# A change to a kernel

A Trainium2 kernel in raw Bass. Each change is traced through the code before it is run; then its result is given, and at the end why.

## The inputs

From the reference program:

~~~python
D_MODEL = 2048
BATCH = 1
SEQ = 256
DEPTH = 2
DEC_BATCH = 8
DEC_SEQ = 16
PAST_LEN = 512
CHUNK = 64
N_MIXERS = 2
N_SB_LAYERS = (DEPTH + 1) // 2
N_POOL_LAYERS = DEPTH // 2
N_HEADS = 16
HEAD_DIM = D_MODEL // N_HEADS
Q_BLOCK = 128
POOL_WINDOWS = (2, 4, 8, 16)
N_POOL_GROUPS = len(POOL_WINDOWS)
POOL_GROUP = D_MODEL // N_POOL_GROUPS
POOL_STATE = max(POOL_WINDOWS) - 1
D_FF = -(-8 * D_MODEL // (3 * 256)) * 256
N_MOD = 6
EPS = 1e-6
kernel_name = 'stickbreak_pool_streaming_encoder_step'
_drawn_inputs = setup_inputs
def setup_inputs(seed: int = 0) -> dict:
    key = jax.random.key(seed)
    ks = jax.random.split(key, 24)
    f32 = jnp.float32
    nrm = lambda k, shape, s: jax.random.normal(k, shape, f32) * s
    return {
        'x_prompt': nrm(ks[0], (BATCH, SEQ, D_MODEL), 1.0),
        'x_sample': nrm(ks[1], (DEC_BATCH, DEC_SEQ, D_MODEL), 1.0),
        'c_prompt': nrm(ks[2], (BATCH, D_MODEL), 1.0),
        'c_sample': nrm(ks[3], (DEC_BATCH, D_MODEL), 1.0),
        'cache_k': nrm(ks[4], (N_SB_LAYERS, DEC_BATCH, PAST_LEN, N_HEADS, HEAD_DIM), 1.0),
        'cache_v': nrm(ks[5], (N_SB_LAYERS, DEC_BATCH, PAST_LEN, N_HEADS, HEAD_DIM), 1.0),
        'state_pool': nrm(ks[6], (N_POOL_LAYERS, DEC_BATCH, POOL_STATE, D_MODEL), 1.0),
        'w_ada': nrm(ks[7], (DEPTH, D_MODEL, N_MOD * D_MODEL), 0.5 * D_MODEL ** -0.5),
        'b_ada': nrm(ks[8], (DEPTH, N_MOD * D_MODEL), 0.01),
        'g_mix': 1.0 + nrm(ks[9], (DEPTH, D_MODEL), 0.01),
        'g_ffn': 1.0 + nrm(ks[10], (DEPTH, D_MODEL), 0.01),
        'w_qkv': nrm(ks[11], (N_SB_LAYERS, D_MODEL, 3 * D_MODEL), D_MODEL ** -0.5),
        'g_q': 1.0 + nrm(ks[12], (N_SB_LAYERS, HEAD_DIM), 0.01),
        'g_k': 1.0 + nrm(ks[13], (N_SB_LAYERS, HEAD_DIM), 0.01),
        'w_o': nrm(ks[14], (N_SB_LAYERS, D_MODEL, D_MODEL), D_MODEL ** -0.5),
        'w_pool': nrm(ks[15], (N_POOL_LAYERS, N_POOL_GROUPS, POOL_GROUP, POOL_GROUP), POOL_GROUP ** -0.5),
        'pool_scale': 1.0 + nrm(ks[16], (N_POOL_LAYERS, D_MODEL), 0.1),
        'w_gate': nrm(ks[17], (DEPTH, D_MODEL, D_FF), D_MODEL ** -0.5),
        'w_up': nrm(ks[18], (DEPTH, D_MODEL, D_FF), D_MODEL ** -0.5),
        'w_down': nrm(ks[19], (DEPTH, D_FF, D_MODEL), D_FF ** -0.5),
    }
def setup_inputs(seed=0):
    import zlib
    import numpy as np
    out = dict(_drawn_inputs(seed))
    spreads = {}
    factors = {'b_ada': 3.338, 'g_mix': 5.613, 'g_ffn': 8.0, 'g_q': 8.0, 'g_k': 5.506}
    for name, (base, spread) in spreads.items():
        noise = np.random.default_rng([zlib.crc32(name.encode()), seed]).standard_normal(out[name].shape)
        drawn = base * np.exp(spread * noise) if base else spread * noise
        out[name] = __import__('jax').numpy.asarray(drawn.astype(out[name].dtype))
    for name, factor in factors.items():
        out[name] = (out[name] * factor).astype(out[name].dtype)
    return out
~~~

## The kernel

This version passes the check below. Parts that the changes do not touch are left out, as marked.

~~~python
from contextlib import ExitStack, contextmanager
import numpy as np
import concourse.bass as bass
from concourse import mybir
f32 = mybir.dt.float32
f32r = mybir.dt.float32r
bf16 = mybir.dt.bfloat16
ACT = mybir.ActivationFunctionType
ALU = mybir.AluOpType
AX = mybir.AxisListType
ds = bass.ds
P = 128
D = 2048
KT = D // P
NH, HD = 16, 128
PROMPT, STREAMS, STEP = 256, 8, 16
SAMPLE = STREAMS * STEP
TOK = PROMPT + SAMPLE
# ... lines 19 to 21 left out
FF = 5632
CHUNKS = FF // 512
NC = 1 + STREAMS
NMOD = 6
MODT = NMOD * D // P
# ... lines 27 to 33 left out
W_O = 2 * (3 * HG - EARLY)
W_FFN0 = W_O + 8
W_POOL = W_FFN0 + 5 * CHUNKS
W_FFN1 = W_POOL + 1
FIRST = (0, 4, 1, 5, 2, 6, 3, 7)
ADA_QKV = len(FIRST)
ADA_O = ADA_QKV + 3 * HG - EARLY
ADA_FFN = ADA_O + 4
ADA_POOL = ADA_FFN + 2 * CHUNKS
ADA_END = NMOD * 2 * D // 512
R_O, R_FFN0, R_POOL = 0, 4, 4 + 4 * CHUNKS
R_FFN1 = R_POOL + 4
# ... lines 46 to 49 left out
class Tally:
    def __init__(self, sem):
        self.sem, self.base, self.n, self.i = sem, 0, 0, None
    def mark(self, instruction):
        instruction.then_inc(self.sem, 1)
        self.n += 1
# ... lines 56 to 69 left out
def encoder_step(nc, x_prompt, x_sample, c_prompt, c_sample, cache_k, cache_v, state_pool,
# ... lines 71 to 75 left out
    with ctx:
        sem_of = {}
        def sem(name):
            sem_of[name] = ctx.enter_context(nc.semaphore(name))
            return sem_of[name]
# ... lines 81 to 83 left out
        def at(offset, name, shape, dt=f32):
            return nc.alloc_sbuf_tensor_at(name, shape, dt, offset=arena_start + offset)
# ... lines 86 to 91 left out
        h_hi, H0 = nxt("h_hi", [P, KT, TOK], f32r)
        h_lo, _ = nxt("h_lo", [P, KT, TOK], f32r)
# ... lines 94 to 96 left out
        act_f, R2 = nxt("act_f", [P, 4, TOK])
        act_hi, _ = nxt("act_hi", [P, 4, TOK], f32r)
        act_lo, _ = nxt("act_lo", [P, 4, TOK], f32r)
        modT, _ = nxt("modT", [P, 2, MODT, NC])
        par, _ = nxt("par", [P, 2 * MODT + 5 * KT])
        coef, _ = nxt("coef", [P, KT, NC])
# ... lines 103 to 105 left out
        ones, _ = nxt("ones", [P, P])
# ... lines 107 to 113 left out
        rsb, _ = nxt("rsb", [P, TOK])
# ... lines 115 to 122 left out
        w_mid = at(R1 + 32768, "w_mid", [P, 4, 4, 512])
        c_rest = at(H0 + 42496, "c_rest", [P, KT, NC])
        xrow = at(H0, "xrow", [P, TT, D])
        crow = at(H0 + 24576, "crow", [NC, D])
        csil = at(H0 + 32768, "csil", [NC, D])
# ... lines 128 to 134 stand in the diff
        sum_a = at(R2 + 4160, "sum_a", [P, 2, EXT])
        sum_b = at(R2 + 8320, "sum_b", [P, 2, EXT])
        urow = at(R2 + 12480, "urow", [P, 2, 256])
        hrow = at(R2 + 14528, "hrow", [STREAMS * STATE, 2, 256])
        u_dense = at(R2 + 16576, "u_dense", [P, 2, SAMPLE])
# ... lines 140 to 152 left out
        bank = ctx.enter_context(nc.psum_tensor("bank", [P, 8, 512], f32))
        early_loaded = [sem(f"early_loaded{s}") for s in range(EARLY)]
        early_hi, early_lo, early_used = sem("early_hi"), sem("early_lo"), sem("early_used")
        ada_loaded, ada_used = [sem(f"ada_loaded{s}") for s in range(4)], sem("ada_used")
# ... lines 157 to 159 left out
        hi_ready, lo_ready, sub_used = sem("hi_ready"), sem("lo_ready"), sem("sub_used")
# ... lines 161 to 164 left out
        cT_done, c_ready, parT_done, par_ready = sem("cT_done"), sem("c_ready"), sem("parT_done"), sem("par_ready")
        top_rest = sem("top_rest")
# ... lines 167 to 173 stand in the diff
        qk_taken, qk_ready, v_taken = sem("qk_taken"), sem("qk_ready"), sem("v_taken")
        stored = [sem("stored_qv"), sem("stored_k")]
# ... lines 176 to 187 left out
        residual_taken = sem("residual_taken")
# ... lines 189 to 197 left out
        def quads(t, k0, n=4):
            v = t[:, k0:k0 + n, :]
            return v[:, :, 0:PROMPT], v[:, :, PROMPT:TOK].rearrange("p k (b t) -> p k b t", b=STREAMS)
        def per_stream(m, n=4):
            return m[:, :, 1:NC].unsqueeze(3).to_broadcast([P, n, STREAMS, STEP])
# ... lines 203 to 213 left out
        def norm_plan(n):
            layer, ffn = n // 2, n % 2
# ... lines 216 to 220 left out
        def other_half(i):
# ... lines 222 to 231 stand in the diff
            def load(W, s, src):
                sp.wait_ge(lo_ready, 4 * W + s - 3)
                sp.dma_start(raw[:, s], src).then_inc(raw_loaded[s], 16)
            def load_first(i, j):
                if i:
                    sp.wait_ge(ada_used, 4 * i + j - 3)
# ... lines 238 to 366 left out
        def _(pool):
            step = Tally(pool_step)
# ... lines 369 to 418 left out
        def _(act):
            step = Tally(act_step)
# ... lines 421 to 425 left out
            def hi(W, subs):
                for s in subs:
                    act.wait_ge(raw_loaded[s], 16 * W + 16)
                    free(W, s)
                    act.activation(w_hi[:, s], raw[:, s], ACT.Copy).then_inc(hi_ready, 1)
            def top(W, subs):
                for s in subs:
                    act.wait_ge(raw_loaded[s], 16 * W + 16)
                    free(W, s)
                    act.activation(w_top[:, s, 0], raw[:, s], ACT.Copy).then_inc(hi_ready, 1)
            def mixed(W, n):
                W, s = unit(W, n)
                if n % 2:
                    top(W, [s])
                else:
                    hi(W, [s])
            def dense(W, n):
                W, s = unit(W, n)
                hi(W, [s])
            def mod_out(used, a, acc_bank, done=sub_used):
                act.wait_ge(done, used)
                if not isinstance(a, int) or a:
                    act.wait_ge(ada_t, a)
                act.activation(mod[:], bank[:, acc_bank, :], ACT.Copy).then_inc(mod_ready, 1)
            def early(d):
                s = d % EARLY
                act.wait_ge(early_loaded[s], 16 * (d // EARLY + 1))
# ... lines 453 to 484 stand in the diff
                src = x_prompt[0, t * P:(t + 1) * P] if t < 2 else x_sample.rearrange("b t n -> (b t) n")
# ... lines 486 to 488 left out
            for i, g in enumerate((g_mix, g_ffn)):
                for l in range(2):
                    r = KT * (2 * i + l)
                    act.dma_start(prow[r:r + KT, 2], g[l].rearrange("(a n) -> a n", n=P)).then_inc(par_loaded, 16)
            act.dma_start(prow[4 * KT:5 * KT, 2], pool_scale[0].rearrange("(a n) -> a n", n=P)).then_inc(par_loaded, 16)
            for i, g in enumerate((g_q, g_k)):
                act.dma_start(gqk[:, i], g[0:1, :].to_broadcast([P, HD])).then_inc(gqk_loaded, 16)
# ... lines 496 to 498 left out
            for t in range(TT):
                if t >= 2:
                    act.wait_ge(row_summed, t - 1)
                act.activation(row_sq[:, t % 2], xrow[:, t], ACT.Square).then_inc(row_squared, 1)
            mod_out(4, 0, 6, ada_used)
            for i in range(1, 12, 2):
                t, q = i // 4, i % 4
                act.wait_ge(xT_done, i + 1)
                act.activation(x[:, 4 * q:4 * q + 4, t * P:(t + 1) * P],
                               bank[:, i % 6].rearrange("p (k c) -> p k c", k=4), ACT.Copy).then_inc(xT_act, 1)
# ... lines 509 to 520 stand in the diff
                else:
                    act.wait_ge(sub_used, 8 * (n - EARLY) + 7)
            def square_heads(n):
# ... lines 524 to 527 left out
                act.activation(sq[:], bank[:, qkv_half(n):qkv_half(n) + 3, :], ACT.Square).then_inc(qksq_ready, 1)
            def values_out(n):
# ... lines 530 to 532 left out
                act.activation(qkv_out[:, 0], bank[:, qkv_half(n):qkv_half(n) + 3, :], ACT.Copy).then_inc(v_taken, 1)
# ... lines 534 to 579 left out
            with loop(act, 0, HG, {step: 8}) as g:
# ... lines 581 to 628 left out
                act.activation(h_hi[:, ds(g * 4, 4), PROMPT:TOK], o_f[:], ACT.Copy).then_inc(ofhi_ready, 1)
            act.wait_ge(o_split, HG + 1)
            for n in range(4):
# ... lines 632 to 653 stand in the diff
                mixed(W, 10); mod_out(4 * W + 8, a, 3); mixed(W, 11)
                for n in range(12, 16):
                    mixed(W, n)
                dense(W, 16); dense(W, 17)
                for m in range(4):
# ... lines 659 to 666 stand in the diff
                gate_out(4 * W + 4)
                dense(W, 7)
                for n in range(8, 11):
                    dense(W, n)
                for m in range(4):
                    acts_hi(c, m)
                dense(W, 11)
                if not last:
                    for n in range(12, 16):
# ... lines 676 to 683 stand in the diff
                act.dma_start(hrow[:, j % 2], hist_rows[:, 256 * j:256 * j + 256]).then_inc(hist_loaded[j % 2], 16)
            load_hist(0)
            load_hist(1)
            for j in range(8):
                act.wait_ge(hist_done, j + 1)
                hist = ext_views(ext)[2]
                act.wait_ge(xr_ready, XR[2] + j + 1)
                act.activation(hist, bank[:, 1, 0:240].rearrange("p (k b t) -> p k b t", k=2, b=STREAMS),
                               ACT.Copy).then_inc(hist_taken, 1)
# ... lines 693 to 696 left out
                act.wait_ge(hs_ready, XR[2] + j + 1)
                act.activation(u_dense[:].rearrange("p k (b t) -> p k b t", b=STREAMS), ext_views(ext)[1], ACT.Copy).then_inc(u_ready, 1)
# ... lines 699 to 703 left out
                act.activation(urow[:], bank[:, 0, :].rearrange("p (t n) -> p t n", t=2), ACT.Copy).then_inc(uT_taken, 1)
                act.wait_ge(dif_ready, j + 1)
                dif = (sum_b, sum_a, sum_b, sum_a)[j // 2]
                act.activation(h_hi[:, 2 * j:2 * j + 2, :], dif[:, :, 0:TOK], ACT.Copy).then_inc(difhi_ready, 1)
# ... lines 708 to 715 stand in the diff
            for i in range(1, 12, 2):
                t, q = i % TT, i // TT
                act.wait_ge(yT_done, i + 1)
                act.activation(yrow[:, t, q * 512:(q + 1) * 512], bank[:, i % 6], ACT.Copy).then_inc(y_act, 1)
        @block.vector
        def _(dve):
            step = Tally(dve_step)
            def own():
                dve.wait_ge(dve_step, step.value())
            def lo(W, subs):
                for s in subs:
                    dve.wait_ge(hi_ready, 4 * W + s + 1)
                    dve.tensor_tensor(w_lo[:, s], raw[:, s], w_hi[:, s].bitcast(f32), ALU.subtract).then_inc(lo_ready, 1)
            def mid(W, s):
                dve.wait_ge(hi_ready, 4 * W + s + 1)
                dve.tensor_tensor(w_mid[:, s], raw[:, s], w_top[:, s, 0], ALU.subtract).then_inc(lo_ready, 1)
                dve.wait_ge(lo_ready, 4 * W + s + 1)
                dve.tensor_tensor(w_top[:, s, 1], w_mid[:, s], mid_top(s), ALU.subtract).then_inc(top_rest, 1)
            def mixed(W, n):
                W, s = unit(W, n)
                if n % 2:
                    mid(W, s)
                else:
                    lo(W, [s])
            def dense(W, n):
                W, s = unit(W, n)
                lo(W, [s])
            def mod_in(a, t_bank, part=None):
# ... lines 744 to 746 left out
                dve.tensor_tensor(modA[:, m, :],
                                  bank[:, t_bank, 0:4 * NC].rearrange("p (k c) -> p k c", k=4),
                                  bias, ALU.add).then_inc(ada_done, 1)
            def norm_coef(n, k0=0, tiles=KT):
                scale, _, gain, layer = norm_plan(n)
                dve.wait_ge(ada_done, (k0 // 2 + 2, ADA_O + 2, ADA_POOL, ADA_END)[n])
# ... lines 753 to 792 stand in the diff
                step.mark(dve.tensor_tensor(tmp_s[:].rearrange("p k (b t) -> p k b t", b=STREAMS),
                                            ps[:, :, PROMPT:TOK].rearrange("p k (b t) -> p k b t", b=STREAMS),
                                            per_stream(mod), ALU.mult))
                for k in range(4):
                    xv = x[:, m0 + k, 0:PROMPT]
# ... lines 798 to 800 left out
                dve.tensor_tensor(xs, xs, tmp_s[:], ALU.add).then_inc(residual_taken, 1)
            ADD = 5
            def c_pieces():
                dve.tensor_copy(c32[:, :, 0:NC], c_cols).then_inc(c32_ready, 1)
                dve.wait_ge(c32_ready, 2)
                dve.tensor_tensor(c_rest[:], c_cols, c32[:, :, 0:NC], ALU.subtract).then_inc(c32_ready, 1)
# ... lines 807 to 809 left out
                dve.tensor_tensor(c32[:, :, 2 * NC:3 * NC], c_rest[:], c32[:, :, NC:2 * NC], ALU.subtract).then_inc(c32_ready, 1)
            def early(d):
                s = d % EARLY
                dve.wait_ge(early_hi, d + 1)
                dve.tensor_tensor(w_lo[:, s], early_raw[:, s], w_hi[:, s].bitcast(f32), ALU.subtract).then_inc(early_lo, 1)
            dve.memset(c_all[:, KT * NC:], 0.0).then_inc(c_ready, 1)
# ... lines 816 to 831 left out
            dve.tensor_scalar(row_sum[:, 0:TT], row_sum[:, 0:TT], 1.0 / D, EPS, ALU.mult, ALU.add).then_inc(row_summed, 1)
            dve.wait_ge(parT_done, 1)
            dve.tensor_copy(par[:], bank[:, 7, 0:2 * MODT + 5 * KT]).then_inc(par_ready, 1)
# ... lines 835 to 842 left out
            for t in range(TT):
                dve.tensor_scalar(diag[:, t], ident[:], row_sum[:, t:t + 1], None, ALU.mult).then_inc(diag_ready, 1)
# ... lines 845 to 849 left out
            for g in range(4):
                i = 2 * g
                if g:
                    mod_in(i, 7, FIRST[i]); early(i)
# ... lines 854 to 861 stand in the diff
            dve.wait_ge(gqk_loaded, 32)
# ... lines 863 to 866 left out
            def head_vars(n):
# ... lines 868 to 871 left out
                dve.tensor_scalar(r, r, 1.0 / HD, EPS, ALU.mult, ALU.add).then_inc(qkvar_ready, 1)
            def head_gain(n):
# ... lines 874 to 878 left out
                dve.tensor_tensor(out, ps, gain, ALU.mult).then_inc(qk_taken, 1)
            def head_scale(n):
                r, _, out = head_views(n)
                count = 2 * (n // 3) + n % 3 + 1
                dve.wait_ge(qkrs_ready, count)
# ... lines 884 to 916 left out
            with loop(dve, 0, HG, {step: 8}) as g:
# ... lines 918 to 995 left out
                dve.tensor_tensor(o_f[:], o_f[:], o_new[:], ALU.add).then_inc(of_ready, 1)
                dve.wait_ge(ofhi_ready, g + 1)
                k = ds(g * 4, 4)
                dve.tensor_tensor(h_lo[:, k, PROMPT:TOK], o_f[:], h_hi[:, k, PROMPT:TOK].bitcast(f32), ALU.subtract).then_inc(o_split, 1)
            own()
            for n in range(4):
                mixed(W_O, n)
            for i in range(4):
                W = W_O + 2 * i
# ... lines 1005 to 1011 stand in the diff
                dve.wait_ge(sub_used, 4 * W + 7)
                if i:
                    dve.wait_ge(residual_taken, i)
                add_quad(4 * (i % 2), 4 * i, 0, GATE1)
                if i < 3:
# ... lines 1017 to 1024 stand in the diff
                    if m < 3:
                        dve.wait_ge(up_tile, 3 * c + m + 1)
                    else:
                        dve.wait_ge(sub_used, used)
                    dve.tensor_tensor(act_f[:, m], act_f[:, m], bank[:, m, 0:TOK], ALU.mult).then_inc(act_f_ready, 1)
            def down_add(used, s, r, layer):
# ... lines 1031 to 1037 stand in the diff
                for n in range(12, 16):
                    mixed(W, n)
                dense(W, 16); dense(W, 17)
                times_up(c, 4 * W + 15)
                dense(W, 18)
                mod_in(a + 1, 3)
                dense(W, 19)
# ... lines 1045 to 1051 stand in the diff
                times_up(c, 4 * W + 8)
                dense(W, 11)
                for s in range(4):
                    if not last:
                        dense(W, 12 + s)
# ... lines 1057 to 1067 stand in the diff
                add_quad(4, 4 * s, 1, GATE1)
            u_p, u_s, _ = ext_views(ext)
            def mixer_input(j):
                own()
# ... lines 1072 to 1075 left out
                if j == 0:
                    step.mark(dve.memset(ext[:, :, 0:STATE], 0.0))
# ... lines 1078 to 1091 stand in the diff
                    dve.wait_ge(dif_split, j)
                src, span = ext, 1
# ... lines 1094 to 1107 left out
                dve.tensor_tensor(d_p[:, :, 0:16], d_p[:, :, 0:16], u_p[:, :, 0:16], ALU.subtract).then_inc(dif_ready, 1)
                if j < 7:
                    mixer_input(j + 1)
                if j % 2:
# ... lines 1112 to 1122 stand in the diff
            for i in range(0, 12, 2):
                t, q = i % TT, i // TT
# ... lines 1125 to 1127 left out
        def _(pe):
# ... lines 1129 to 1132 left out
            def ada_block(i, acc_bank, first=False):
                if not first:
                    pe.wait_ge(mod_ready, i if i < ADA_QKV else ADA_POOL + i - ADA_QKV)
                for j in range(4):
# ... lines 1137 to 1141 left out
                    last.then_inc(ada_used, 1)
            def ada_sub(W, n, a, j, acc_bank):
# ... lines 1144 to 1153 left out
                last.then_inc(sub_used, 1)
            def ada_turn(a, t_bank, weights=fold3):
                pe.wait_ge(mod_ready, a + 1)
                if not isinstance(a, int) or a:
                    pe.wait_ge(ada_done, a)
                for t in range(4):
# ... lines 1160 to 1174 stand in the diff
                                       act_h[:, k0 + k, :], act_l[:, k0 + k, :], start and k == 0, stop and k == 3)
                last.then_inc(sub_used, 1)
            def tile_features(W, n, m, b0, act_h, act_l, k0, start, stop):
# ... lines 1178 to 1184 left out
            def to_tokens(W, n, b0, j):
                W, s = unit(W, n)
                pe.wait_ge(lo_ready, 4 * W + s + 1)
                pe.wait_ge(h_ready, j + 1)
# ... lines 1189 to 1227 left out
            def early(d, turn=None):
                s, j = d % EARLY, d // EARLY
                pe.wait_ge(early_lo, d + 1)
                pe.wait_ge(h_ready, j + 1)
                for k in range(4):
                    if k == 2 and turn is not None:
                        ada_turn(turn, 7, fold)
                    kt = 4 * j + k
                    for t in range(TT):
                        cols = slice(t * P, (t + 1) * P)
                        out = bank[:, 3 * s + t, :]
                        pe.matmul(out, h_hi[:, kt, cols], w_hi[:, s, k], start=(kt == 0), stop=False)
                        pe.matmul(out, h_hi[:, kt, cols], w_lo[:, s, k], start=False, stop=False)
                        last = pe.matmul(out, h_lo[:, kt, cols], w_hi[:, s, k], start=False, stop=(kt == KT - 1))
                last.then_inc(early_used, 1)
# ... lines 1243 to 1374 left out
            for i in range(4):
                W, a = W_O + 2 * i, ADA_O + i
                b0 = 4 * (i % 2)
                for j in range(4):
                    if i and j == 0:
# ... lines 1380 to 1384 left out
                        last.then_inc(sub_used, 1)
                        pe.wait_ge(residual_taken, i)
# ... lines 1387 to 1392 left out
            def up_tail(W, n):
                for m in range(4):
                    last = tile_features(W, n, m, 0, h_hi, h_lo, 12, False, True)
                    last.then_inc(up_tile if m < 3 else sub_used, 1)
            def down_rest(W, n, r):
                for s in range(1, 4):
                    if s >= 2:
                        pe.wait_ge(residual_taken, r + s - 1)
                    to_features(W, n + s, down_bank(s), act_hi, act_lo, 0, True, True)
# ... lines 1402 to 1409 stand in the diff
                for m in range(4):
                    if m == 3:
                        pe.wait_ge(mod_ready, a + 1)
                    last = tile_features(W, 8, m, 0, h_hi, h_lo, 0, True, False)
                last.then_inc(sub_used, 1)
                pe.wait_ge(gate_taken, c + 1)
                ada_turn(a, 4)
                ada_sub(W, 9, a + 1, 0, 7)
                for j in (1, 2):
                    to_features(W, 8 + 2 * j, 0, h_hi, h_lo, 4 * j, False, False)
                    ada_sub(W, 9 + 2 * j, a + 1, j, 7)
                up_tail(W, 14)
                ada_sub(W, 15, a + 1, 3, 7)
                w, s = unit(W, 16)
                pe.wait_ge(lo_ready, 4 * w + s + 1)
                pe.wait_ge(ada_done, a + 1)
                for k in range(4):
                    pe.wait_ge(act_ready, 4 * c + k + 1)
                    for m in range(3):
                        cols = slice(m * P, (m + 1) * P)
                        product(bank[:, 4 + m, 0:TOK], w_hi[:, s, k, cols], w_lo[:, s, k, cols],
                                act_hi[:, k, :], act_lo[:, k, :], k == 0, k == 3)
                ada_turn(a + 1, 3)
                last = tile_features(W, 16, 3, 4, act_hi, act_lo, 0, True, True)
                last.then_inc(sub_used, 1)
                pe.wait_ge(ada_done, a + 2)
                down_rest(W, 16, r)
# ... lines 1437 to 1444 stand in the diff
                up_tail(W, 7)
# ... lines 1446 to 1448 left out
                for k in range(4):
                    pe.wait_ge(act_ready, 4 * c + k + 1)
                    for m in range(4):
                        cols = slice(m * P, (m + 1) * P)
                        last = product(bank[:, 4 + m, 0:TOK], w_hi[:, s, k, cols], w_lo[:, s, k, cols],
                                       act_hi[:, k, :], act_lo[:, k, :], k == 0, k == 3)
                last.then_inc(sub_used, 1)
# ... lines 1456 to 1462 stand in the diff
                pe.wait_ge(hist_loaded[j % 2], 16 * (j // 2 + 1))
# ... lines 1464 to 1468 left out
            def map_group(s):
                pe.wait_ge(dif_split, 2 * s + 2)
                if s:
                    pe.wait_ge(residual_taken, R_POOL + s)
# ... lines 1473 to 1475 left out
            for j in range(8):
# ... lines 1477 to 1487 left out
                elif j:
                    ada_block(ADA_QKV + j // 2, 2)
# ... lines 1490 to 1496 stand in the diff
            for i in range(12):
                t, q = i % TT, i // TT
                if i == 0:
                    pe.wait_ge(residual_taken, R_END)
# ... lines 1501 to 1525 left out
~~~

## The check

Each version is built for the chip and then run in the instruction-level simulator with its race detector on. The run must end, and the outputs must be finite and agree with the reference within bounds. A version can fail by a data race, a semaphore race, a deadlock, NaN or inf, wrong values, a read of memory that it has not written, or a refusal by the build. The simulator fills memory that was never written with NaN and refuses most reads of bytes that still belong to an earlier tile.

## Change 1, to the kernel above

~~~diff
--- before.py
+++ after.py
@@ -128,7 +128,8 @@
         prow = at(H0 + 40960, "prow", [96, 3, P])
         yrow = at(H0, "yrow", [P, TT, D])
         nbuf = at(R2, "nbuf", [P, 2, 4, TOK])
-        sq_sum = at(R2 + 12288, "sq_sum", [P, 4, TOK])
+        sq_rows = at(H0, "sq_rows", [P, KT, TOK])
+        sq_early = at(H0 + KT * TOK * 4, "sq_early", [P, TOK])
         sq = at(R2, "sq", [P, TT, 512])
         qkv_out = at(R2 + 6144, "qkv_out", [P, 2, TT, 512])
         ext = at(R2, "ext", [P, 2, EXT])
@@ -167,7 +168,7 @@
         c32_ready = sem("c32_ready")
         mod_ready, ada_t, ada_done = sem("mod_ready"), sem("ada_t"), sem("ada_done")
         sq_ready, quad_summed, sq_used = sem("sq_ready"), sem("quad_summed"), sem("sq_used")
-        var_ready, std_ready = sem("var_ready"), sem("std_ready")
+        var_ready, std_ready, half_ready = sem("var_ready"), sem("std_ready"), sem("half_ready")
         xr_ready, hs_ready, hhi_ready, h_ready = sem("xr_ready"), sem("hs_ready"), sem("hhi_ready"), sem("h_ready")
         dve_step, act_step = sem("dve_step"), sem("act_step")
         qksq_ready, qkvar_ready, qkrs_ready = sem("qksq_ready"), sem("qkvar_ready"), sem("qkrs_ready")
@@ -222,10 +223,13 @@
             return 4 * (1 - i % 2)
         def qkv_half(n):
             return 3 * (n % 2)
-        BETWEEN_1 = [[], [2], [3], []]
-        BETWEEN_3 = [[0], [1], [2], [3]]
-        XR, HR = (0, 4, 8, 16), (0, 4, 8, 8)
-        STAT_BANK = (None, 2, 4, 4)
+        BETWEEN = (None, ([], [2], [3], []), None, ([], [2], [3], []))
+        XR, HH, HR = (0, 4, 9, 17), (0, 4, 9, 9), (0, 4, 8, 8)
+        STAT_BANK = (None, 2, 4, 1)
+        def squares(n, g):
+            return sq_rows[:, 4 * g:4 * g + 4] if n == 3 else nbuf[:, g % 2 if n == 1 else 0]
+        def early_sum(n):
+            return sq_early if n == 3 else rsb
         block = ctx.enter_context(nc.Block())
         @block.sync
         def _(sp):
@@ -453,32 +457,33 @@
                 if d >= EARLY:
                     act.wait_ge(early_used, d - EARLY + 1)
                 act.activation(w_hi[:, s], early_raw[:, s], ACT.Copy).then_inc(early_hi, 1)
-            def norm_stats(n):
-                for g in range(4):
-                    act.wait_ge(residual_taken, (R_FFN0, R_POOL, R_FFN1)[n - 1] - 3 + g)
-                    if n >= 2:
-                        act.wait_ge(sub_used, 4 * (W_POOL, W_FFN1)[n - 2])
-                    if g >= 2:
-                        act.wait_ge(quad_summed, 4 * (n - 1) + g - 1)
-                    act.activation(nbuf[:, g % 2], x[:, 4 * g:4 * g + 4, :], ACT.Square).then_inc(sq_ready, 1)
+            def square(n, g):
+                act.wait_ge(residual_taken, (R_FFN0, R_POOL, R_FFN1)[n - 1] - 3 + g)
+                reuse = {1: 2, 2: 1}.get(n)
+                if reuse and g >= reuse:
+                    act.wait_ge(quad_summed, 4 * (n - 1) + g + 1 - reuse)
+                act.activation(squares(n, g), x[:, 4 * g:4 * g + 4, :], ACT.Square).then_inc(sq_ready, 1)
+            def root(n):
                 act.wait_ge(var_ready, n)
                 act.activation(rsb[:], rsb[:], ACT.Sqrt).then_inc(std_ready, 1)
-            def norm_apply(n, W, between):
-                for g in range(4):
-                    for s in between[g]:
+            def norm_apply(n, W):
+                for f in range(2):
+                    norm_tiles(n, 2 * f, 2, f + 1)
+                for g in range(1, 4):
+                    for s in BETWEEN[n][g]:
                         (mixed if n == 1 else dense)(W, s)
-                    norm_quad(n, g)
-            def norm_quad(n, g):
+                    norm_tiles(n, 4 * g, 4, g + 2)
+            def norm_tiles(n, m0, tiles, count):
                 _, shift, _, layer = norm_plan(n)
-                act.wait_ge(xr_ready, XR[n] + g + 1)
-                for k in range(4):
-                    v = nbuf[:, g % 2, k, 0:PROMPT]
-                    m = 4 * g + k
+                act.wait_ge(xr_ready, XR[n] + count)
+                nb = nbuf[:, m0 // 4 % 2, m0 % 4:m0 % 4 + tiles]
+                for k in range(tiles):
+                    m, v = m0 + k, nb[:, k, 0:PROMPT]
                     step.mark(act.activation(v, v, ACT.Identity, bias=modT[:, layer, shift + m, 0:1],
                                              scale=coef[:, m, 0:1]))
                 act.wait_ge(act_step, step.value())
-                act.wait_ge(hs_ready, XR[n] + g + 1)
-                act.activation(h_hi[:, 4 * g:4 * g + 4, :], nbuf[:, g % 2], ACT.Copy).then_inc(hhi_ready, 1)
+                act.wait_ge(hs_ready, XR[n] + count)
+                act.activation(h_hi[:, m0:m0 + tiles, :], nb, ACT.Copy).then_inc(hhi_ready, 1)
             act.dma_start(crow[0:1], c_prompt).then_inc(c_loaded, 16)
             act.dma_start(crow[1:NC], c_sample).then_inc(c_loaded, 16)
             for t in range(TT):
@@ -509,12 +514,12 @@
             act.wait_ge(row_summed, TT + 1)
             act.activation(row_sum[:, 0:TT], row_sum[:, 0:TT], ACT.Sqrt).then_inc(root_ready, 1)
             mod_out(8, 1, 6, ada_used)
-            norm_quad(0, 0)
+            norm_tiles(0, 0, 4, 1)
             early(0); early(1)
             for g in range(1, 4):
                 i = 2 * g
                 mod_out(4 * i + 4, i, 6, ada_used); early(i)
-                mod_out(4 * i + 8, i + 1, 6, ada_used); norm_quad(0, g); early(i + 1)
+                mod_out(4 * i + 8, i + 1, 6, ada_used); norm_tiles(0, 4 * g, 4, g + 1); early(i + 1)
             def block_done(n):
                 if n < EARLY:
                     act.wait_ge(early_used, 7 + n)
@@ -632,22 +637,26 @@
                 mixed(W_O, n)
             for i in range(4):
                 W = W_O + 2 * i
-                for n in range(4, 10):
+                mixed(W, 4); mixed(W, 5)
+                if i:
+                    square(1, i - 1)
+                for n in range(6, 10):
                     mixed(W, n)
                 if i < 3:
                     mixed(W, 10)
                 mod_out(4 * W + 8, ADA_O + i, other_half(i) + 3)
                 if i < 3:
                     mixed(W, 11)
-            norm_stats(1)
-            norm_apply(1, W_FFN0, BETWEEN_1)
+            square(1, 3)
+            root(1)
+            norm_apply(1, W_FFN0)
             def acts_hi(c, m):
                 act.wait_ge(act_f_ready, 4 * c + m + 1)
                 act.activation(act_hi[:, m], act_f[:, m], ACT.Copy).then_inc(act_hi_ready, 1)
             def gate_out(used):
                 act.wait_ge(sub_used, used)
                 act.activation(act_f[:], bank[:, 4:8, 0:TOK], ACT.Silu).then_inc(gate_taken, 1)
-            def mixed_chunk(W, c, a, following):
+            def mixed_chunk(W, c, a, following, last=False):
                 for n in range(4, 10):
                     mixed(W, n)
                 gate_out(4 * W + 7)
@@ -659,8 +668,10 @@
                     acts_hi(c, m)
                 mod_out(4 * W + 16, a + 1, 7)
                 dense(W, 18); dense(W, 19)
-                for n in range(20, 24):
-                    following(W, n)
+                for s in range(4):
+                    following(W, 20 + s)
+                    if last:
+                        square(2, s)
             def dense_chunk(W, c, last=False):
                 for n in range(4, 7):
                     dense(W, n)
@@ -676,8 +687,8 @@
                         dense(W, n)
             with act.Fori(0, CHUNKS - 1) as c:
                 mixed_chunk(W_FFN0 + c * 5, c, ADA_FFN + c * 2, mixed)
-            mixed_chunk(W_FFN0 + 5 * (CHUNKS - 1), CHUNKS - 1, ADA_FFN + 2 * (CHUNKS - 1), dense)
-            norm_stats(2)
+            mixed_chunk(W_FFN0 + 5 * (CHUNKS - 1), CHUNKS - 1, ADA_FFN + 2 * (CHUNKS - 1), dense, last=True)
+            root(2)
             def load_hist(j):
                 if j >= 2:
                     act.wait_ge(hist_done, j - 1)
@@ -708,8 +719,11 @@
                 if j % 2 == 0:
                     i = ADA_QKV + j // 2
                     mod_out(4 * i + 4, ADA_POOL + j // 2, 2, ada_used)
-            norm_stats(3)
-            norm_apply(3, W_FFN1, BETWEEN_3)
+                if j == 6:
+                    square(3, 0)
+            square(3, 1); dense(W_FFN1, 0); square(3, 2); dense(W_FFN1, 1); square(3, 3)
+            root(3)
+            norm_apply(3, W_FFN1)
             with act.Fori(0, CHUNKS - 1) as c:
                 dense_chunk(W_FFN1 + c * 3, c + CHUNKS)
             dense_chunk(W_FFN1 + 3 * (CHUNKS - 1), 2 * CHUNKS - 1, last=True)
@@ -753,40 +767,55 @@
                 step.mark(dve.scalar_tensor_tensor(coef[:, k0:k0 + tiles], modT[:, layer, scale + k0:scale + k0 + tiles, :], 1.0,
                                                    parG[:, gain + k0:gain + k0 + tiles].unsqueeze(2).to_broadcast([P, tiles, NC]),
                                                    ALU.add, ALU.mult))
+            def square_sum(n, g):
+                sq4, early = squares(n, g), early_sum(n)
+                dve.wait_ge(sq_ready, 4 * (n - 1) + g + 1)
+                step.mark(dve.tensor_tensor(sq4[:, 0:2], sq4[:, 0:2], sq4[:, 2:4], ALU.add))
+                own()
+                if g == 0:
+                    dve.tensor_tensor(early[:], sq4[:, 0], sq4[:, 1], ALU.add).then_inc(quad_summed, 1)
+                elif g < 3:
+                    step.mark(dve.tensor_tensor(sq4[:, 0], sq4[:, 0], sq4[:, 1], ALU.add))
+                    own()
+                    dve.wait_ge(quad_summed, 4 * (n - 1) + g)
+                    dve.tensor_tensor(early[:], early[:], sq4[:, 0], ALU.add).then_inc(quad_summed, 1)
+                else:
+                    dve.tensor_tensor(sq4[:, 0], sq4[:, 0], sq4[:, 1], ALU.add).then_inc(quad_summed, 1)
             def norm_root(n):
-                for g in range(4):
-                    dve.wait_ge(sq_ready, 4 * (n - 1) + g + 1)
-                    dve.tensor_reduce(sq_sum[:, g], nbuf[:, g % 2].rearrange("p k t -> p t k"), AX.X, ALU.add).then_inc(quad_summed, 1)
                 dve.wait_ge(sq_used, n)
                 dve.tensor_scalar(rsb[:], bank[:, STAT_BANK[n], 0:TOK], 1.0 / D, EPS, ALU.mult, ALU.add).then_inc(var_ready, 1)
                 dve.wait_ge(std_ready, n)
                 step.mark(dve.reciprocal(rsb[:], rsb[:]))
                 own()
-            def norm_scale(n, g):
+            def norm_scale(n, m0, tiles, count):
                 _, shift, _, layer = norm_plan(n)
-                nb = nbuf[:, g % 2]
-                dve.tensor_tensor(nb, x[:, 4 * g:4 * g + 4, :], rsb[:].unsqueeze(1).to_broadcast([P, 4, TOK]),
+                nb = nbuf[:, m0 // 4 % 2, m0 % 4:m0 % 4 + tiles]
+                dve.tensor_tensor(nb, x[:, m0:m0 + tiles, :], rsb[:].unsqueeze(1).to_broadcast([P, tiles, TOK]),
                                   ALU.mult).then_inc(xr_ready, 1)
-                dve.wait_ge(xr_ready, XR[n] + g + 1)
+                dve.wait_ge(xr_ready, XR[n] + count)
                 s = nb[:, :, PROMPT:TOK].rearrange("p k (b t) -> p k b t", b=STREAMS)
-                step.mark(dve.tensor_tensor(s, s, per_stream(coef[:, 4 * g:4 * g + 4, :]), ALU.mult))
+                step.mark(dve.tensor_tensor(s, s, per_stream(coef[:, m0:m0 + tiles, :], tiles), ALU.mult))
                 own()
-                m = shift + 4 * g
-                dve.tensor_tensor(s, s, per_stream(modT[:, layer, m:m + 4, :]), ALU.add).then_inc(hs_ready, 1)
-            def norm_split(n, g):
-                dve.wait_ge(hhi_ready, HR[n] + g + 1)
-                dve.tensor_tensor(h_lo[:, 4 * g:4 * g + 4, :], nbuf[:, g % 2], h_hi[:, 4 * g:4 * g + 4, :].bitcast(f32),
-                                  ALU.subtract).then_inc(h_ready, 1)
-            def norm_apply(n, W, between):
-                for g in range(5):
-                    if g < 4:
-                        if g >= 2:
-                            dve.wait_ge(h_ready, HR[n] + g - 1)
-                        norm_scale(n, g)
-                        for s in between[g]:
-                            (mixed if n == 1 else dense)(W, s)
-                    if g:
-                        norm_split(n, g - 1)
+                m = shift + m0
+                dve.tensor_tensor(s, s, per_stream(modT[:, layer, m:m + tiles, :], tiles), ALU.add).then_inc(hs_ready, 1)
+            def norm_split(n, m0, tiles, count, done=h_ready):
+                dve.wait_ge(hhi_ready, HH[n] + count)
+                dve.tensor_tensor(h_lo[:, m0:m0 + tiles, :], nbuf[:, m0 // 4 % 2, m0 % 4:m0 % 4 + tiles],
+                                  h_hi[:, m0:m0 + tiles, :].bitcast(f32), ALU.subtract).then_inc(done, 1)
+            def norm_apply(n, W):
+                norm_scale(n, 0, 2, 1)
+                norm_scale(n, 2, 2, 2)
+                norm_split(n, 0, 2, 1, half_ready)
+                norm_split(n, 2, 2, 2)
+                for g in range(1, 4):
+                    if g >= 2:
+                        dve.wait_ge(h_ready, HR[n] + g - 1)
+                    norm_scale(n, 4 * g, 4, g + 2)
+                    for s in BETWEEN[n][g]:
+                        (mixed if n == 1 else dense)(W, s)
+                    if g >= 2:
+                        norm_split(n, 4 * g - 4, 4, g + 1)
+                norm_split(n, 12, 4, 5)
             def add_quad(b0, m0, layer, gate):
                 ps = bank[:, b0:b0 + 4, 0:TOK]
                 mod = modT[:, layer, gate + m0:gate + m0 + 4, :]
@@ -854,8 +883,8 @@
                 mod_in(i + 1, 7, FIRST[i + 1])
                 norm_coef(0, 4 * g, 4)
                 own()
-                norm_scale(0, g)
-                norm_split(0, g)
+                norm_scale(0, 4 * g, 4, g + 1)
+                norm_split(0, 4 * g, 4, g + 1)
                 if not g:
                     early(0)
                 early(i + 1)
@@ -1005,7 +1034,10 @@
                 mixed(W, 4)
                 if i:
                     mod_in(ADA_O + i - 1, other_half(i))
-                for n in range(5, 10):
+                mixed(W, 5); mixed(W, 6)
+                if i:
+                    square_sum(1, i - 1)
+                for n in range(7, 10):
                     mixed(W, n)
                 if i < 3:
                     mixed(W, 10)
@@ -1017,8 +1049,9 @@
                     mixed(W, 11)
             mod_in(ADA_O + 3, other_half(3))
             norm_coef(1)
+            square_sum(1, 3)
             norm_root(1)
-            norm_apply(1, W_FFN0, BETWEEN_1)
+            norm_apply(1, W_FFN0)
             def times_up(c, used):
                 dve.wait_ge(gate_taken, c + 1)
                 for m in range(4):
@@ -1031,7 +1064,7 @@
                 dve.wait_ge(sub_used, used)
                 dve.wait_ge(residual_taken, r + s)
                 add_quad(down_bank(s), 4 * s, layer, GATE2)
-            def mixed_chunk(W, c, a, layer, r, following):
+            def mixed_chunk(W, c, a, layer, r, following, last=False):
                 for n in range(4, 12):
                     mixed(W, n)
                 mod_in(a, 4)
@@ -1045,7 +1078,10 @@
                 dve.wait_ge(ada_done, a + 2)
                 for s in range(4):
                     down_add(4 * W + 17 + s, s, r, layer)
-                    following(W, 20 + s)
+                    if not last or s < 3:
+                        following(W, 20 + s)
+                    if last and s < 3:
+                        square_sum(2, s)
             def dense_chunk(W, c, r, last=False):
                 for n in range(4, 11):
                     dense(W, n)
@@ -1057,11 +1093,12 @@
                     down_add(4 * W + 9 + s, s, r, 1)
             with loop(dve, 0, CHUNKS - 1, {step: 4 * ADD}) as c:
                 mixed_chunk(W_FFN0 + c * 5, c, ADA_FFN + c * 2, 0, R_FFN0 + c * 4, mixed)
-            mixed_chunk(W_FFN0 + 5 * (CHUNKS - 1), CHUNKS - 1, ADA_FFN + 2 * (CHUNKS - 1), 0, R_FFN0 + 4 * (CHUNKS - 1), dense)
+            mixed_chunk(W_FFN0 + 5 * (CHUNKS - 1), CHUNKS - 1, ADA_FFN + 2 * (CHUNKS - 1), 0, R_FFN0 + 4 * (CHUNKS - 1), dense, last=True)
             norm_coef(2)
-            norm_root(2)
             gate = modT[:, 1, GATE1:GATE1 + KT, :]
             step.mark(dve.tensor_tensor(gate, gate, parG[:, 4 * KT:5 * KT].unsqueeze(2).to_broadcast([P, KT, NC]), ALU.mult))
+            square_sum(2, 3)
+            norm_root(2)
             def pooled(s):
                 dve.wait_ge(sub_used, 4 * W_POOL + s + 1)
                 dve.wait_ge(residual_taken, R_POOL + s)
@@ -1078,14 +1115,15 @@
                 step.mark(dve.tensor_tensor(u_p, xp, rsb[:, 0:PROMPT].unsqueeze(1).to_broadcast([P, 2, PROMPT]), ALU.mult))
                 rs_s = rsb[:, PROMPT:TOK].rearrange("p (b t) -> p b t", b=STREAMS).unsqueeze(1).to_broadcast([P, 2, STREAMS, STEP])
                 dve.tensor_tensor(u_s, xs, rs_s, ALU.mult).then_inc(xr_ready, 1)
-                dve.wait_ge(xr_ready, 8 + j + 1)
+                dve.wait_ge(xr_ready, XR[2] + j + 1)
                 step.mark(dve.tensor_tensor(u_s, u_s, per_stream(coef[:, 2 * j:2 * j + 2, :], 2), ALU.mult))
                 own()
                 dve.tensor_tensor(u_s, u_s, per_stream(modT[:, 1, SHIFT1 + 2 * j:SHIFT1 + 2 * j + 2, :], 2), ALU.add).then_inc(hs_ready, 1)
             mixer_input(0)
+            dense(W_FFN0 + 5 * (CHUNKS - 1), 23)
             for j in range(8):
                 g, w = j // 2, WINDOWS[j // 2]
-                dve.wait_ge(hs_ready, 8 + j + 1)
+                dve.wait_ge(hs_ready, XR[2] + j + 1)
                 dve.wait_ge(hist_taken, j + 1)
                 dve.wait_ge(u_ready, j + 1)
                 if j:
@@ -1112,11 +1150,13 @@
                     mod_in(ADA_POOL + j // 2, 3)
                 if j >= 3 and j % 2:
                     pooled(g - 1)
+            norm_coef(3)
+            square_sum(3, 0); square_sum(3, 1); dense(W_FFN1, 0); square_sum(3, 2); dense(W_FFN1, 1)
             pooled(3)
+            square_sum(3, 3)
             dve.wait_ge(pool_stored, 16 * 9 * 8)
-            norm_coef(3)
             norm_root(3)
-            norm_apply(3, W_FFN1, BETWEEN_3)
+            norm_apply(3, W_FFN1)
             with loop(dve, 0, CHUNKS - 1, {step: 4 * ADD}) as c:
                 dense_chunk(W_FFN1 + c * 3, c + CHUNKS, R_FFN1 + c * 4)
             dense_chunk(W_FFN1 + 3 * (CHUNKS - 1), 2 * CHUNKS - 1, R_FFN1 + 4 * (CHUNKS - 1), last=True)
@@ -1160,15 +1200,17 @@
                     last = pe.matmul(bank[:, t_bank, t * NC:(t + 1) * NC], mod[:, t * P:(t + 1) * P], weights[:], start=True, stop=True)
                 last.then_inc(ada_t, 1)
             def norm_stats(n):
-                stat_bank = STAT_BANK[n]
-                for g in range(4):
-                    pe.wait_ge(quad_summed, 4 * (n - 1) + g + 1)
-                    last = pe.matmul(bank[:, stat_bank, 0:TOK], ones[:], sq_sum[:, g], start=(g == 0), stop=(g == 3))
-                last.then_inc(sq_used, 1)
-            def to_features(W, n, b0, act_h, act_l, k0, start, stop):
+                out = bank[:, STAT_BANK[n], 0:TOK]
+                pe.wait_ge(quad_summed, 4 * n - 1)
+                pe.matmul(out, ones[:], early_sum(n)[:], start=True, stop=False)
+                pe.wait_ge(quad_summed, 4 * n)
+                pe.matmul(out, ones[:], squares(n, 3)[:, 0], start=False, stop=True).then_inc(sq_used, 1)
+            def to_features(W, n, b0, act_h, act_l, k0, start, stop, second_half=None):
                 W, s = unit(W, n)
                 pe.wait_ge(lo_ready, 4 * W + s + 1)
                 for k in range(4):
+                    if k == 2 and second_half:
+                        pe.wait_ge(h_ready, second_half)
                     for m in range(4):
                         cols = slice(m * P, (m + 1) * P)
                         last = product(bank[:, b0 + m, 0:TOK], w_hi[:, s, k, cols], w_lo[:, s, k, cols],
@@ -1402,8 +1444,11 @@
             def mixed_chunk(W, c, a, r, hr):
                 pe.wait_ge(residual_taken, r - 1)
                 for j in range(4):
-                    pe.wait_ge(h_ready, hr + j + 1)
-                    to_features(W, 2 * j, 4, h_hi, h_lo, 4 * j, j == 0, j == 3)
+                    if j:
+                        pe.wait_ge(h_ready, hr + j + 1)
+                    else:
+                        pe.wait_ge(half_ready, 1)
+                    to_features(W, 2 * j, 4, h_hi, h_lo, 4 * j, j == 0, j == 3, None if j else hr + 1)
                     if j == 0:
                         pe.wait_ge(residual_taken, r)
                     ada_sub(W, 2 * j + 1, a, j, 3)
@@ -1437,8 +1482,11 @@
             def dense_chunk(W, c, r, hr):
                 pe.wait_ge(residual_taken, r - 1)
                 for j in range(4):
-                    pe.wait_ge(h_ready, hr + j + 1)
-                    to_features(W, j, 4, h_hi, h_lo, 4 * j, j == 0, j == 3)
+                    if j:
+                        pe.wait_ge(h_ready, hr + j + 1)
+                    else:
+                        pe.wait_ge(half_ready, 2)
+                    to_features(W, j, 4, h_hi, h_lo, 4 * j, j == 0, j == 3, None if j else hr + 1)
                 pe.wait_ge(residual_taken, r)
                 for j in range(3):
                     to_features(W, 4 + j, 0, h_hi, h_lo, 4 * j, j == 0, False)
@@ -1456,7 +1504,6 @@
                 down_rest(W, 8, r)
             with pe.Fori(0, CHUNKS) as c:
                 mixed_chunk(W_FFN0 + c * 5, c, ADA_FFN + c * 2, R_FFN0 + c * 4, 4)
-            pe.wait_ge(residual_taken, R_POOL)
             norm_stats(2)
             u_p, u_s, _ = ext_views(ext)
             def turn_history(j):
@@ -1490,7 +1537,6 @@
                 if j >= 2 and j % 2 == 0:
                     map_group(j // 2 - 1)
             map_group(3)
-            pe.wait_ge(residual_taken, R_FFN1)
             norm_stats(3)
             with pe.Fori(0, CHUNKS) as c:
                 dense_chunk(W_FFN1 + c * 3, c + CHUNKS, R_FFN1 + c * 4, 8)
~~~

### Trace

1. The hunks in order.
- Layout: `sq_sum` (R2+12288) goes. `sq_rows` [P,16,384] at H0 and `sq_early` at H0+24576 arrive.
- Semaphore `half_ready` is new.
- Constants: `XR` and `BETWEEN` change, `STAT_BANK[3]` goes 4 to 1, and `HH`, `squares` and `early_sum` appear.
- ACT: `norm_stats` splits into `square` and `root`. `norm_tiles` handles 2 or 4 tiles. Squares move into the W_O loop, the last mixed chunk and the pool loop.
- DVE: `tensor_reduce` becomes adds in `square_sum`, `norm_split` takes a `done` semaphore, unit 23 moves after `mixer_input(0)`, and `norm_coef(3)` moves up.
- PE: `norm_stats` uses two matmuls, `half_ready` waits appear, and the waits on `R_POOL` and `R_FFN1` go.

2. Counts. Norm 0 raises `xr_ready`, `hs_ready` and `hhi_ready` by 4. Norm 1 now raises each by 5, to 9. The mixer raises `xr_ready` and `hs_ready` by 8, to 17, and `hhi_ready` not at all. That gives `XR = (0, 4, 9, 17)` and `HH = (0, 4, 9, 9)`. `h_ready` gains 4 in norm 1, because the first split goes to `half_ready`, so `HR[3]` is 8. PE's `hr` values 4 and 8 still hold, and `half_ready` reaches 1 and then 2, as waited. The mixer literals become `XR[2]`. Whether an unprinted PE line holds a literal 8 cannot be seen.

3. Norm 1 squares. In trip i=1, ACT runs `square(1, 0)`, waiting `residual_taken` 4-3+0=1, which DVE gave in trip 0. DVE's `square_sum(1, 0)` waits `sq_ready` 1. ACT issues unit 6 after the square, and DVE needs unit 6 before its sum, so no cycle forms. For g=2 the reuse wait is `quad_summed` 0+2+1-2=1, given in trip 1; for g=3 it is 2. After the loop `square(1,3)` waits residual 4, which trip 3 gave. Could the earlier squares overwrite `sq` or `qkv_out`, which share R2? The attention lines and store waits are left out. The first square follows a residual of W_O, and the old version printed no store wait between that point and its own writes.

4. Does `square_sum` order itself? The first add is marked and followed by `own()`. For g=1 and 2 the second add is marked and followed by `own()`, then `dve.wait_ge(quad_summed, 4 * (n - 1) + g)` covers the old `early`. The Vector engine page warns that in-order issue does not make a dependent read safe; every dependent read here has a wait. For g=3 the final add carries the increment PE waits on. The operands are SBUF fp32 and at most [P,2,384].

5. `norm_stats(1)` on PE writes bank 2 after `quad_summed` 3, which implies residual 3, so trip 2 (banks 0 to 3) has been taken. Trip 3 uses banks 4 to 7, its ada accumulator bank 3 and its turn bank 0. The second matmul waits 4. `norm_root` overwrites `rsb`, which PE read, only after `dve.wait_ge(sq_used, n)`. `quad_summed` 4 also implies residual 4, so banks 4 to 7 are free for the first FFN chunk although it waits only r-1=3.

6. Norm 2 uses `nbuf[:, 0]`, the bytes of `act_f`, while PE still reads `act_hi` and `act_lo`. In the last chunk r=44. `square(2,0)` waits residual 45, set by `down_add(0)`, which waits for PE's unit 16. PE waited `act_ready` for all four tiles before that, so `act_f` appears consumed, though the line raising `act_ready` is not printed. `act_hi` at R2+6144 is untouched, since g=1..3 reuse slot 0 with `quad_summed` 5, 6, 7. Those values come from sums 0, 1, 2.

7. Is there a cycle there? ACT alternates unit 20+s with square s; DVE alternates `down_add(s)`, unit 20+s and sum s. PE's units 18 and 19 wait residual r+1 and r+2, neither of which needs a square that DVE has yet to release. ACT's unit 23 comes before `square(2,3)` and needs nothing from the delayed DVE unit 23. The next load into `raw` slot 3 waits `lo_ready` 4*W_FFN1, met after that DVE unit; `map_group(3)` comes later still.

8. `norm_stats(2)` writes bank 4 after `quad_summed` 7, so residual is 47 and `down_add(2)` is done. `down_bank` is not printed, but PE's waits (s=2 needs s=0 taken, s=3 needs s=1) show two alternating halves, with s=0 at bank 4. So s=3 lies in banks 0 to 3 and bank 4 is free. `quad_summed` 8 implies residual 48, replacing the removed wait. `hrow` lies in `act_lo`: `load_hist(0)` follows `root(2)`, hence residual 48 and all down products.

9. Norm 3 places squares over `h_hi`. `square(3, g)` waits residual 49+g. For g=0, `pooled(0)` at DVE j=3 waits PE's `map_group(0)`, the reader of tiles 0..3, so tiles 0..3 of both halves are dead. `sq_early` covers `h_lo` tile 0, written only after that. Difference writes at j=6 and 7 go to tiles 12..15. `square(3,3)` waits 52, after `map_group(3)`. No slot is reused, so no reuse wait is needed.

10. Order around it: ACT at j=6 needs `pooled(0)`, finished at j=3. ACT then runs square 1, unit 0, square 2 (residual 51, DVE j=7), unit 1, square 3. DVE runs sums 0 and 1, unit 0, sum 2, unit 1, then `pooled(3)`. Square 3 waits on `pooled(3)`, which waits only on PE and residual 51. No cycle.

11. Could `norm_coef(3)` overwrite `coef` early? ACT's prompt scaling at j=7 is not printed, but it should precede the dense copy raising `u_ready`, and DVE waits `u_ready` 8 at j=7. `ada_done` 48 needs the j=7 `mod_in`, issued before.

12. Bank 1 in `norm_stats(3)`: ACT's history read at j=7 raised `hist_taken`, which DVE awaited before `quad_summed` 11. The first dense chunk waits only residual 51, while `pooled(3)` read banks 4 to 7. PE has by then passed `quad_summed` 12, which needs `square(3,3)`, hence residual 52. Overwriting `h_hi` follows `sq_used` 3 through `var_ready`.

13. `norm_apply`: two half scales fill slot 0, tiles 0..1 and 2..3. Split 0 raises `half_ready`, split 1 `h_ready`. Group 1 uses slot 1; group 2 waits `h_ready` HR+1 before rewriting slot 0. That increment is on the DVE instruction after split 0. In-order completion of two DVE reads is not stated outright by the Trainium skill, although its Vector page says an unheld next operation starts as the pipe empties. The mixer relies on it too: the `u_s` product raises `xr_ready` for the earlier `u_p`. Group 3 waits HR+2, after split(4). ACT's counts 1,2,3,4,5 match DVE's. PE starts k=0,1 on `half_ready`, then waits `hr+1` at k=2. Units 2 and 3 run in the same order on both engines. `pool_stored` still precedes the `nbuf` writes.

14. Loop step totals are unchanged, since every new mark lies outside the counted loops. Shapes agree, with `per_stream(..., tiles)` given 2 or 4.

15. Weighing: no fault is found. The riskiest access is `square(3, g)` over live `h_hi`, closed by `act.wait_ge(residual_taken, (R_FFN0, R_POOL, R_FFN1)[n - 1] - 3 + g)`. Remaining doubt rests on unprinted counts and the attention-phase R2 buffers. The forecast is a pass.

Verdict before the run: it passes the check (chance of passing: 82 in 100).

### Result

The version passed the check. It also gave the right result on a Trainium2 chip.

## Why change 1 passed

A near version failed with a data race:

~~~text
RaceCondition: Single-core race (core 0)
READ(ext_93) without proper synchronization with prior op WRITE(ext_93) which is DVE instruction #1184, but this READ is only synchronized with DVE instructions through #1181.
Prior Instruction I-3934 : DVE TensorTensor out=[dt.float32@ext_93_set+286:[[1038, 128], [519, 2], [31, 8], [1, 16]]] in=[dt.float32@x_49_set+256:[[6144, 128], [384, 2], [1, 128]], dt.float32@rsb_72_set+256:[[384, 128], [0, 2], [1, 128]]] op=AluOpType.mult  update:S[xr_ready]++1
[cut]
~~~

From that version to this one:

~~~diff
--- before.py
+++ after.py
@@ -1116,5 +1116,5 @@
                 rs_s = rsb[:, PROMPT:TOK].rearrange("p (b t) -> p b t", b=STREAMS).unsqueeze(1).to_broadcast([P, 2, STREAMS, STEP])
                 dve.tensor_tensor(u_s, xs, rs_s, ALU.mult).then_inc(xr_ready, 1)
-                dve.wait_ge(xr_ready, 8 + j + 1)
+                dve.wait_ge(xr_ready, XR[2] + j + 1)
                 step.mark(dve.tensor_tensor(u_s, u_s, per_stream(coef[:, 2 * j:2 * j + 2, :], 2), ALU.mult))
                 own()
@@ -1124,5 +1124,5 @@
             for j in range(8):
                 g, w = j // 2, WINDOWS[j // 2]
-                dve.wait_ge(hs_ready, 8 + j + 1)
+                dve.wait_ge(hs_ready, XR[2] + j + 1)
                 dve.wait_ge(hist_taken, j + 1)
                 dve.wait_ge(u_ready, j + 1)
~~~

The place where the near version broke is the mixer's `u_s` chain. Norm 1 now scales in five pieces (two of 2 tiles, three of 4), so with norm 0's 4 `xr_ready` stands at 9, not 8, when the mixer starts.

In `mixer_input(j)` the product into `u_s` raises `xr_ready` to 10 + j, and the next DVE instruction multiplies `u_s` in place. `dve.wait_ge(xr_ready, XR[2] + j + 1)`, with `XR[2]` = 9, waits for exactly that 10 + j.

The near version kept `8 + j + 1`, which is 9 + j: already reached before the product was issued, so the wait held nothing. The message fits. The prior write is DVE #1184, a TensorTensor mult of `x` and `rsb` into `ext` with `update:S[xr_ready]++1`, and the read is synchronized only through #1181. The reading instruction is cut off; likely it is the `per_stream(coef...)` multiply. In the kernel before the change the base was 8, so the literal was right there. The other line that differs corrects the base of `hs_ready`, also 9 now, in the same way; the message does not report that wait.

The rule comes from the message and from the Trainium skill's VectorE page: a same-engine read after a write needs ordering, here a semaphore wait, and the automatic pipeline drain does not supply it. The near version was not run on a chip as far as shown; this version gave the right result there.

The trace in hindsight. The forecast was right. Step 2 decided it: it recounted 4 + 5 = 9 and noted that "The mixer literals become `XR[2]`", though it did not say what a stale 8 would do. Step 15 ranked the squares over `h_hi` as riskiest instead.

Step 13 is false in "an unheld next operation starts as the pipe empties": the VectorE page says a next op that is not held starts earlier. Its "The mixer relies on it too" rests on ACT's prompt scaling, which is not printed; the printed `act.wait_ge(xr_ready, XR[2] + j + 1)` stands before the history copy, and the `u_p` product carries its own `step.mark`.

Steps 3, 6, 8 and 11 leaned on left-out lines: the attention stores, the line raising `act_ready`, `down_bank`, and ACT's prompt scaling. The result settles these only for the simulator's check and the reported chip run.

To carry over. When a change alters how many pieces a stage signals in, recompute the base of every later wait on that running semaphore, including bare literals in a different stage: a base one too low leaves a wait that is met before its producer runs.
